# A change to a kernel

A Trainium2 kernel in Tile. Each change is traced through the code before it is run; then its result is given, and at the end why.

## The inputs

From the reference program:

~~~python
D_MODEL = 2048
BATCH = 1
SEQ = 256
DEPTH = 2
GRID_W = 64
CTX_LEN = 256
EPS = 1e-6
NA_HEADS = 8
NA_HEAD_DIM = 128
WIN_R = 8
WIN_C = 16
MLA_HEADS = 8
MLA_Q_RANK = 512
MLA_KV_RANK = 512
MLA_NOPE_DIM = 128
MLA_ROPE_DIM = 64
MLA_V_DIM = 128
MLA_SCALE = (MLA_NOPE_DIM + MLA_ROPE_DIM) ** -0.5
Q_BLOCK = 128
ROPE_BASE = 10000.0
DN_QK_HEADS = 16
DN_V_HEADS = 32
DN_K_DIM = 128
DN_V_DIM = 128
CONV_K = 5
CHUNK = 64
NA_WIDTH = NA_HEADS * NA_HEAD_DIM
MLA_WIDTH = MLA_HEADS * MLA_V_DIM
AB_MIX_WIDTH = NA_WIDTH + MLA_WIDTH
AB_SPLITS = (NA_WIDTH, NA_WIDTH, NA_WIDTH, MLA_Q_RANK, MLA_KV_RANK, MLA_ROPE_DIM, AB_MIX_WIDTH)
AB_IN_WIDTH = sum(AB_SPLITS)
DN_QK_WIDTH = DN_QK_HEADS * DN_K_DIM
DN_MIX_WIDTH = DN_V_HEADS * DN_V_DIM
DN_CONV_WIDTH = 2 * DN_QK_WIDTH + DN_MIX_WIDTH
DN_SPLITS = (DN_CONV_WIDTH, DN_MIX_WIDTH, 2 * DN_V_HEADS, 2 * DN_V_HEADS)
DN_IN_WIDTH = sum(DN_SPLITS)
F32 = jnp.float32
kernel_name = 'hybrid_na_mla_gdn_prefix_trunk'
def setup_inputs(seed: int = 0) -> dict:
    key = jax.random.key(seed)
    ks = iter(jax.random.split(key, 32))
    nrm = lambda shape, scale: jax.random.normal(next(ks), shape, F32) * scale
    ne, no = (DEPTH + 1) // 2, DEPTH // 2
    d = D_MODEL
    dt = jnp.exp(jax.random.uniform(next(ks), (no, 2, DN_V_HEADS), F32, minval=float(np.log(1e-3)), maxval=float(np.log(1e-1))))
    return {
        'x': nrm((BATCH, SEQ, d), 1.0),
        'c': nrm((BATCH, d), 1.0),
        'ctx': nrm((BATCH, CTX_LEN, d), 1.0),
        'c_ctx': nrm((d,), 1.0),
        'ab_w_mod': nrm((ne, d, 3 * d), d ** -0.5),
        'ab_b_mod': nrm((ne, 3 * d), 0.02),
        'ab_norm': 1.0 + nrm((ne, d), 0.1),
        'ab_w_in': nrm((ne, d, AB_IN_WIDTH), d ** -0.5),
        'ab_rpb': nrm((ne, NA_HEADS, 2 * WIN_R - 1, 2 * WIN_C - 1), 0.5),
        'ab_q_norm': 1.0 + nrm((ne, MLA_Q_RANK), 0.1),
        'ab_w_qb': nrm((ne, MLA_Q_RANK, MLA_HEADS * (MLA_NOPE_DIM + MLA_ROPE_DIM)), MLA_Q_RANK ** -0.5),
        'ab_kv_norm': 1.0 + nrm((ne, MLA_KV_RANK), 0.1),
        'ab_w_kvb': nrm((ne, MLA_KV_RANK, MLA_HEADS * (MLA_NOPE_DIM + MLA_V_DIM)), MLA_KV_RANK ** -0.5),
        'ab_w_out': nrm((ne, AB_MIX_WIDTH, d), AB_MIX_WIDTH ** -0.5),
        'dn_w_mod': nrm((no, d, 3 * d), d ** -0.5),
        'dn_b_mod': nrm((no, 3 * d), 0.02),
        'dn_norm': 1.0 + nrm((no, d), 0.1),
        'dn_w_in': nrm((no, d, DN_IN_WIDTH), d ** -0.5),
        'dn_conv': nrm((no, CONV_K, DN_CONV_WIDTH), CONV_K ** -0.5),
        'dn_a_log': jnp.log(jax.random.uniform(next(ks), (no, 2, DN_V_HEADS), F32, minval=1.0, maxval=16.0)),
        'dn_dt_bias': dt + jnp.log(-jnp.expm1(-dt)),
        'dn_o_norm': 1.0 + nrm((no, DN_V_DIM), 0.1),
        'dn_w_out': nrm((no, DN_MIX_WIDTH, d), DN_MIX_WIDTH ** -0.5),
        'final_norm': 1.0 + nrm((d,), 0.1),
    }
def setup_inputs(seed=0):
    import zlib
    import numpy as np
    out = dict(_drawn_inputs(seed))
    spreads = {}
    factors = {'ab_b_mod': 3.918,
     'ab_q_norm': 8.0,
     'ab_kv_norm': 4.017,
     'ab_rpb': 3.858,
     'dn_b_mod': 4.105}
    for name, (base, spread) in spreads.items():
        noise = np.random.default_rng([zlib.crc32(name.encode()), seed]).standard_normal(out[name].shape)
        drawn = base * np.exp(spread * noise) if base else spread * noise
        out[name] = __import__('jax').numpy.asarray(drawn.astype(out[name].dtype))
    for name, factor in factors.items():
        out[name] = (out[name] * factor).astype(out[name].dtype)
    return out
~~~

## The kernel

This version passes the check below. Parts that the changes do not touch are left out, as marked.

~~~python
import math
from contextlib import ExitStack, nullcontext
import concourse.bass as bass
import concourse.tile as tile
from concourse import mybir
from concourse._compat import with_exitstack
F32 = mybir.dt.float32
F32R = mybir.dt.float32r
AF = mybir.ActivationFunctionType
ALU = mybir.AluOpType
AX = mybir.AxisListType
PSUM = bass.MemoryType.PSUM
D = 2048
KT = 16
S = 256
T = 512
EPS = 1e-6
NA_SCALE = 128 ** -0.5
MLA_SCALE = 192 ** -0.5
NEG = -1.0e30
@with_exitstack
def trunk_kernel(ctx: ExitStack, tc: tile.TileContext, g):
    nc = tc.nc
    V, A, PE, P = nc.vector, nc.scalar, nc.tensor, nc.gpsimd
    const = ctx.enter_context(tc.tile_pool(name="const", bufs=1))
    wp = ctx.enter_context(tc.tile_pool(name="wp", bufs=2))
    big = ctx.enter_context(tc.tile_pool(name="big", bufs=1))
    dram = ctx.enter_context(tc.tile_pool(name="dram", bufs=1, space=bass.MemoryType.DRAM))
    mmp = ctx.enter_context(tc.tile_pool(name="mmp", bufs=2, space=PSUM))
    def mm_tile():
        return mmp.tile([128, T], F32, name="mm", tag="mm")
    def scratch(name, shape):
        return dram.tile(shape, F32, name=name, tag=name)
    def cst(name, shape, src=None):
        t = const.tile(shape, F32, name=name, tag=name)
        if src is not None:
            nc.scalar.dma_start(t, src)
        return t
    cc = cst("cc", [128, KT, 2], g["cond"])
    ident = cst("ident", [128, 128], g["ident"])
    ones = cst("ones", [128, 128])
    V.memset(ones, 1.0)
    half = cst("half", [128, 4])
    V.memset(half, -0.5)
    root = cst("root", [128, 4])
    V.memset(root, 0.5)
    epsv = cst("epsv", [128, 4])
    V.memset(epsv, EPS)
    vecs = cst("vecs", [128, 16 * 3 + 8 + 48 * 2 + 1], g["vecs"])
    ab_gain, dn_gain, f_gain = vecs[:, 0:16], vecs[:, 16:32], vecs[:, 32:48]
    q_gain, kv_gain = vecs[:, 48:52], vecs[:, 52:56]
    ab_bmod, dn_bmod = vecs[:, 56:104], vecs[:, 104:152]
    o_gain = vecs[:, 152:153]
    mods = [cst(f"mod{l}", [128, 48, 2]) for l in range(2)]
    Am = [cst(f"Am{l}", [128, KT, 2]) for l in range(2)]
    def load_raw(src, n=1024):
        raw = wp.tile([128, 1024], F32, name="raw", tag="raw", bufs=4)
        nc.sync.dma_start(raw[:, :n], src)
        return raw
    def split(raw, m=1024):
        hi = wp.tile([128, 1024], F32R, name="whi", tag="whi", bufs=3)
        lo = wp.tile([128, 1024], F32R, name="wlo", tag="wlo", bufs=3)
        A.copy(hi[:, :m], raw[:, :m])
        V.tensor_tensor(lo[:, :m], raw[:, :m], hi[:, :m].bitcast(F32), op=ALU.subtract)
        return hi, lo
    def load_split(src, n=2048):
        return [split(load_raw(src[:, c:min(n, c + 1024)], min(1024, n - c)), min(1024, n - c))
                for c in range(0, n, 1024)]
    def dense(ps, w, off, kt, xh, xl, k0=0, sl=slice(0, T), first=True, last=True):
        for k in range(kt):
            c = off + k * 128
            wh, wl = w[c // 1024]
            c = slice(c % 1024, c % 1024 + 128)
            PE.matmul(ps, wh[:, c], xh[:, k0 + k, sl], start=first and k == 0, stop=False)
            PE.matmul(ps, wh[:, c], xl[:, k0 + k, sl], start=False, stop=False)
            end = PE.matmul(ps, wl[:, c], xh[:, k0 + k, sl], start=False, stop=last and k == kt - 1)
        return end.ins
    def dense2(ps, w, off, kt, x, k0=0, first=True, last=True):
        p2 = ps.rearrange("p (c s) -> p c s", c=2)
        for k in range(kt):
            c = off + k * 128
            wh, wl = w[c // 1024]
            c = slice(c % 1024, c % 1024 + 128)
            start, stop = first and k == 0, last and k == kt - 1
            if stop:
                PE.matmul(p2[:, 0], wl[:, c], x[:, 0, k0 + k], start=False, stop=False)
            PE.matmul(p2, wh[:, c], x[:, :, k0 + k], start=start, stop=stop)
            if not stop:
                PE.matmul(p2[:, 0], wl[:, c], x[:, 0, k0 + k], start=False, stop=False)
    def sliced(wsrc, units, k0, n, xh, xl, pst, first, last):
        m = 128 * n
        raw = wp.tile([128, 1024], F32, name="raw", tag="raw", bufs=4)
        for e in range(2):
            nc.sync.dma_start(raw[:, m * e:m * e + m], wsrc[units[e]][:, 128 * k0:128 * k0 + m])
        w = split(raw, 2 * m)
        for e in range(2):
            dense(pst[e], [w], m * e, n, xh, xl, k0=k0, first=first, last=last)
    mod_loads = []
    def adaln(l, ps, pm, tp, order, bufs=3, after=None):
        wm, bmod, gain = ((g["ab_wm"], ab_bmod, ab_gain), (g["dn_wm"], dn_bmod, dn_gain))[l]
        for f0, n in order:
            ch, m = f0 // 4, 128 * n
            pmod = ps.tile([128, 512], F32, name="pmod", tag=pm[0], bufs=1)
            for kg in range(4):
# ... lines 105 to 107 left out
                if half == 0:
                    raw = [tp.tile([128, 1024], F32, name="mraw", tag="mraw", bufs=bufs) for _ in range(4 * m // w)]
# ... lines 110 to 121 left out
            acc = tp.tile([128, 512], F32, name="macc", tag="mraw", bufs=bufs)
            V.tensor_copy(acc[:, :m], pmod[:, :m])
            pt = ps.tile([128, 4, 128], F32, name="pmt", tag=pm[1], bufs=1)
# ... lines 125 to 135 left out
    def adaln_lanes(l, ps, pm, tp, chunks, after=None):
        wm, bmod, gain = ((g["ab_wm"], ab_bmod, ab_gain), (g["dn_wm"], dn_bmod, dn_gain))[l]
        for ch in chunks:
            acc = tp.tile([128, 2, 512], F32, name="lacc", tag="lacc", bufs=1)
            for kg in range(4):
                for i in range(2):
                    raw = tp.tile([128, 2, 512], F32, name="mraw", tag="mraw", bufs=3)
                    with tc.issue_after(after) if after else nullcontext():
                        nc.sync.dma_start(raw, wm[ch, kg].rearrange("p (q c) -> p q c", q=4)[:, 2 * i:2 * i + 2])
                    for q in range(2):
                        k = 4 * kg + 2 * i + q
                        for s in range(2):
                            if k == 0:
                                V.tensor_scalar(acc[:, s], raw[:, q], cond[:, k, s:s + 1], None, op0=ALU.mult)
                            else:
                                V.scalar_tensor_tensor(acc[:, s], raw[:, q], cond[:, k, s:s + 1], acc[:, s],
                                                       op0=ALU.mult, op1=ALU.add)
                    if i == 0 or kg < 3:
                        yield
            pt = ps.tile([128, 4, 2], F32, name="pml", tag=pm, bufs=1)
            for j in range(4):
                for s in range(2):
                    PE.matmul(pt[:, j, s:s + 1], acc[:, s, j * 128:j * 128 + 128], ones[:, 0:1], start=True, stop=True)
            f = slice(4 * ch, 4 * ch + 4)
            md = mods[l][:, f]
            V.tensor_tensor(md, pt, bmod[:, f].unsqueeze(2).broadcast_to([128, 4, 2]), op=ALU.add)
            if 4 <= ch < 8:
                f = slice(4 * ch - 16, 4 * ch - 12)
                V.tensor_scalar(Am[l][:, f], md, 1.0, None, op0=ALU.add)
                V.tensor_tensor(Am[l][:, f], Am[l][:, f], gain[:, f].unsqueeze(2).broadcast_to([128, 4, 2]), op=ALU.mult)
            yield
    def steps(it, n=1000):
        for _ in range(n):
            if next(it, it) is it:
                break
    def rstd_bcast(squares, nb, dim, ps, tag, tp, sq_tag="sq"):
        ss = ps.tile([128, 4], F32, name="ss", tag=tag, bufs=1)
        for tb in range(nb):
            for i, t in enumerate(squares[tb]):
                PE.matmul(ss[:, tb:tb + 1], t, ones[:, 0:1], start=i == 0, stop=i == len(squares[tb]) - 1)
        ms = tp.tile([128, 4], F32, name="ms", tag="ms")
        V.tensor_scalar(ms[:, :nb], ss[:, :nb], 1.0 / dim, EPS, op0=ALU.mult, op1=ALU.add)
        rs = tp.tile([128, 4], F32, name="rs", tag="rs")
        P.tensor_tensor(rs[:, :nb], ms[:, :nb], half[:, :nb], op=ALU.pow)
        dg = tp.tile([128, 4, 128], F32, name="dg", tag=sq_tag)
        rb = ps.tile([128, 512], F32, name="rb", tag=tag, bufs=1)
        for tb in range(nb):
            V.tensor_scalar(dg[:, tb], ident, rs[:, tb:tb + 1], None, op0=ALU.mult)
            PE.matmul(rb[:, tb * 128:(tb + 1) * 128], ones, dg[:, tb], start=True, stop=True)
        return rb
    def blocks_of(*tiles, n=T):
        return [[t[:, c:c + 128] for t in tiles] for c in range(0, n, 128)]
    def add_squares(acc, srcs, first, tp, n=T, sq_tag="sq", last=False):
        sq = acc if first else tp.tile([128, T], F32, name="sq", tag=sq_tag)
        m = n // len(srcs)
        for i, x in enumerate(srcs):
            A.activation(sq[:, i * m:(i + 1) * m], x, AF.Square)
        if not first and not last:
            V.tensor_tensor(acc[:, :n], acc[:, :n], sq[:, :n], op=ALU.add)
        return sq
    def modulate(l, src, rb, hh, hl, tp, ks=range(KT)):
        for k in ks:
            h = tp.tile([128, T], F32, name="mh", tag="mh", bufs=3)
# ... lines 199 to 210 left out
    def parts_tile(name):
        return big.tile([128, 2, KT, T], F32R, name=name, tag="hx")
    hx = parts_tile("hx")
    hh, hl = hx[:, 0], hx[:, 1]
    x1d = scratch("x1d", [128, KT, S])
    wab = g["ab_w"]
    abx = tc.alloc_tile_pool(name="abx", bufs=1)
    cond = abx.tile([128, KT, 32], F32, name="cond", tag="cond")
    xA = abx.tile([128, KT, S], F32, name="xA", tag="xA")
    xB = abx.tile([128, KT, S], F32, name="xB", tag="xB")
    NS, NP, MB = 16, 4, 7
    TR = 2
    with tc.tile_pool(name="s0", bufs=2) as tp, tc.tile_pool(name="s0p", bufs=1, space=PSUM) as ps:
        V.memset(cond, 0.0)
        A.activation(cond[:, :, 0:2], cc, AF.Silu)
        xs = ((xA, g["xT"]), (xB, g["cT"]))
        for j in range(0, KT, 4):
            for x, src in xs:
                nc.sync.dma_start(x[:, j:j + 4], src[:, j:j + 4])
        xq = tp.tile([128, 6, 4, S], F32, name="xq", tag="zs", bufs=1)
        sums = [xq[:, 0], xq[:, 1]]
        for j in range(0, KT, 4):
            for i, (x, _) in enumerate(xs):
                sq = xq[:, i if j == 0 else 2 + (j // 2 + i) % 4]
                A.activation(sq, x[:, j:j + 4], AF.Square)
                if j > 0:
                    V.tensor_tensor(sums[i], sums[i], sq, op=ALU.add)
        for t in sums:
            V.tensor_tensor(t[:, 0:2], t[:, 0:2], t[:, 2:4], op=ALU.add)
            V.tensor_tensor(t[:, 0], t[:, 0], t[:, 1], op=ALU.add)
        rb = rstd_bcast([b for t in sums for b in blocks_of(t[:, 0], n=S)], 4, D, ps, "pz3", tp)
        rbs = tp.tile([128, T], F32, name="rbs", tag="rbs", bufs=1)
        V.tensor_copy(rbs, rb)
        pz = [ps.tile([128, T], F32, name=f"pz{i}", tag=f"pz{i}") for i in range(NP)]
        zs = tp.tile([128, NS - NP, T], F32, name="zs", tag="zs", bufs=1)
        GROUPS = [(0, 1), (1, 1), (2, 2),(4,2),(6,2), (8, 4), (12, 4)]
        def mods_of(j):
            k0, n = GROUPS[j]
            return adaln(0, ps, ("pmod", "aux"), tp, [(k0, n), (16 + k0, n)], bufs=MB)
        def modulate_of(j, r=rbs):
            k0, n = GROUPS[j]
            modulate(0, lambda k, s: (xA, xB)[s][:, k], r, hh, hl, tp, range(k0, k0 + n))
# ... lines 253 to 270 left out
        go = [abx.tile([128, KT, S], F32, name="goA", tag="xA"), abx.tile([128, KT, S], F32, name="goB", tag="xB")]
# ... lines 272 to 275 left out
    with tc.tile_pool(name="ab", bufs=2, reuse_waits="tile") as tp, \
            tc.tile_pool(name="abp", bufs=2, space=PSUM, reuse_waits="tile") as ps:
        u, last_mm = NS, None
        mr = tc.alloc_tile_pool(name="mr", bufs=2)
        def later(pool, parts, after=None):
            for l, chunks, lanes in parts:
                if lanes:
                    yield from adaln_lanes(l, ps, "pm", pool, chunks, after)
                else:
                    yield from adaln(l, ps, ("pm", "pm"), pool, [(4 * ch, 4) for ch in chunks], after=after)
        ahead, pace = later(mr, ((0, range(8, 12), 1), (1, (0, 1), 1))), 1
        def unit(xh, xl, src=None):
            nonlocal u, last_mm
            if src is None:
                src = wab[u]
                u += 1
            p = mm_tile()
            for c in range(0, 2048, 1024):
                last_mm = dense(p, load_split(src[:, c:c + 1024], 1024), 0, 8, xh, xl, k0=c // 128, first=c == 0, last=c > 0)
                steps(ahead, pace)
            return p
# ... lines 297 to 300 left out
        def parts(src, name, n=T, scale=1.0, pool=None, bufs=1):
            t = (pool or tp).tile([128, 2, n], F32R, name=name, tag=name, bufs=bufs)
            both(t[:, 0], t[:, 1], src, scale)
            return t
        def both(hi, lo, src, scale=1.0):
            if scale == 1.0:
                A.copy(hi, src)
                V.tensor_tensor(lo, src, hi.bitcast(F32), op=ALU.subtract)
            else:
                A.mul(hi, src, scale)
                V.scalar_tensor_tensor(lo, src, scale, hi.bitcast(F32), op0=ALU.mult, op1=ALU.subtract)
        def product(ps, a, b, first, last):
            for i, (x, y) in enumerate(((0, 0), (0, 1), (1, 0))):
                PE.matmul(ps, a(x), b(y), start=first and i == 0, stop=last and i == 2)
        def attend(qT, kT, vT, h, bias=None, rope=None):
            pv = ps.tile([128, 4, 128], F32, name="pv", tag="tr", bufs=TR)
            for b in range(4):
                PE.transpose(pv[:, b], vT[:, b * 128:(b + 1) * 128], ident)
            vt = parts(pv.rearrange("p b d -> p (b d)"), "vt")
            po = ps.tile([128, T], F32, name="po", tag="st", bufs=1)
            for s in range(2):
                nk = 4 if s == 0 else 2
                c0 = 0 if s == 0 else S
                N = nk * 128
                PT = tp.tile([128, 2, 4, S], F32R, name="PT", tag="PT", bufs=1)
                for qb in range(2):
                    q0 = s * S + qb * 128
                    sp = ps.tile([128, T], F32, name="sp", tag="sp")
                    product(sp[:, :N], lambda i: qT[:, i, q0:q0 + 128], lambda i: kT[:, i, c0:T], True, rope is None)
                    if rope is not None:
                        qr, kr = rope
                        product(sp[:, :N], lambda i: qr[i][:, q0:q0 + 128], lambda i: kr[i][:, c0:T], False, True)
                    if s == 0 and bias is not None:
                        V.tensor_tensor(sp[:, :S], sp[:, :S], bias[:, qb], op=ALU.add)
                    mx = tp.tile([128, 1], F32, name="mx", tag="mx")
                    V.tensor_reduce(mx, sp[:, :N], axis=AX.X, op=ALU.max, negate=True)
                    pr = tp.tile([128, T], F32, name="pr", tag="pr")
                    sm = tp.tile([128, 1], F32, name="sm", tag="sm")
                    A.activation(pr[:, :N], sp[:, :N], AF.Exp, bias=mx, accum_out=sm)
                    rc = tp.tile([128, 1], F32, name="rc", tag="rc")
                    V.reciprocal(rc, sm)
                    V.tensor_scalar(pr[:, :N], pr[:, :N], rc, None, op0=ALU.mult)
                    pt = ps.tile([128, 4, 128], F32, name="pt", tag="tr", bufs=TR)
                    for b in range(nk):
                        PE.transpose(pt[:, b], pr[:, b * 128:(b + 1) * 128], ident)
                    qs = slice(qb * 128, (qb + 1) * 128)
                    both(PT[:, 0, :nk, qs], PT[:, 1, :nk, qs], pt[:, :nk])
                for b in range(nk):
                    c = (b if s == 0 else 2 + b) * 128
                    product(po[:, s * S:(s + 1) * S], lambda i: vt[:, i, c:c + 128], lambda i: PT[:, i, b],
                            b == 0, b == nk - 1)
                V.tensor_tensor(go[s][:, h], po[:, s * S:(s + 1) * S], go[s][:, h], op=ALU.mult)
        def keep(p, name):
            t = tp.tile([128, T], F32, name=name, tag=name, bufs=1)
            A.copy(t, p)
            return t
        def na_head(h):
            bias = tp.tile([128, 2, S], F32, name="bias", tag="bias")
            nc.sync.dma_start(bias, g["rpb"][h])
            qT = parts(unit(hh, hl), "qT", scale=NA_SCALE)
            kT = parts(unit(hh, hl), "kT")
            vT = keep(unit(hh, hl), "vT")
            return qT, kT, vT, h, bias
# ... lines 364 to 368 left out
        cr = tc.alloc_tile_pool(name="cr", bufs=1, reuse_waits="tile")
        craw = cr.tile([128, 8, T], F32, name="craw", tag="craw")
        rbl = []
        rbl2 = tp.tile([128, 2, T], F32, name="rbl", tag="vt", bufs=1)
# ... lines 373 to 381 left out
        rt = tp.tile([128, 2 * S + 128], F32, name="ropet", tag="ropet", bufs=1)
        nc.scalar.dma_start(rt, g["ropet"])
        cosT, sinT, perm = rt[:, :S], rt[:, S:2 * S], rt[:, 2 * S:]
        def roped(p, scale, parts_of):
            out = tp.tile([128, T], F32, name="rope", tag="rope", bufs=1)
# ... lines 387 to 390 left out
            pp = ps.tile([128, S], F32, name="pp", tag="tr", bufs=TR)
            PE.matmul(pp, perm, out[:, :S], start=True, stop=True)
            t = tp.tile([128, S], F32, name="rtmp", tag="mtmp")
            V.tensor_tensor(t, pp, sinT, op=ALU.mult)
            V.tensor_tensor(out[:, :S], out[:, :S], cosT, op=ALU.mult)
            V.tensor_tensor(out[:, :S], out[:, :S], t, op=ALU.add)
            for r, hi, lo in parts_of:
                both(hi, lo, out[r])
        kr = tp.tile([128, 2, T], F32R, name="kr", tag="kr", bufs=1)
        roped(krp, 1.0, [(slice(0, 128), kr[:, 0], kr[:, 1])])
        na7 = na_head(7)
        cx = parts_tile("cx")
        ch, qr = cx[:, 0], cx[:, 1]
        for i, gain in enumerate((q_gain, kv_gain)):
            for k in range(4):
                j = 4 * i + k
                V.scalar_tensor_tensor(craw[:, j], craw[:, j], gain[:, k:k + 1], rbl[i], op0=ALU.mult, op1=ALU.mult)
                A.copy(ch[:, j], craw[:, j])
                V.tensor_tensor(ch[:, 8 + j], craw[:, j], ch[:, j].bitcast(F32), op=ALU.subtract)
        cr.release()
        mr = tc.alloc_tile_pool(name="mr2", bufs=2, reuse_waits="tile")
        ahead = later(mr, ((1, (2, 3, 8), 0),))
        rows = slice(0, 64), slice(64, 128)
        attend(*na7)
        w = load_split(g["ab_wqr"])
        for j in range(4):
            p = mm_tile()
            dense(p, w, j * 512, 4, ch, ch[:, 8:])
            for e in range(2):
                A.activation(qr[rows[1 - e], 4 * j + 2 * e:4 * j + 2 * e + 2],
                             ones[rows[1 - e], 0:1].unsqueeze(2).broadcast_to([64, 2, T]), AF.Copy, scale=0.0)
            roped(p, MLA_SCALE, [(rows[e], *[qr[rows[e], 4 * j + 2 * e + i] for i in range(2)]) for e in range(2)])
        for h in range(8):
            w = load_split(g["ab_wb"][h], 1536)
            o = []
            for j, (k0, name, sc) in enumerate(((0, "qT", MLA_SCALE), (4, "kT", 1.0), (4, "vT", 1.0))):
                p = mm_tile()
                last_mm = dense(p, w, j * 512, 4, ch, ch[:, 8:], k0)
                o.append(keep(p, name) if name == "vT" else parts(p, name, scale=sc))
            steps(ahead, 1)
            attend(*o, 8 + h, None, ([qr[:, 2 * h + i] for i in range(2)], [kr[:, i] for i in range(2)]))
        steps(ahead)
        steps(later(mr, ((1, (9,), 0),), last_mm))
        pace = 0
        gx = parts_tile("gx")
        gh, gl = gx[:, 0], gx[:, 1]
        for k in range(KT):
            for s in range(2):
                sl = slice(s * S, (s + 1) * S)
                A.copy(gh[:, k, sl], go[s][:, k])
                V.tensor_tensor(gl[:, k, sl], go[s][:, k], gh[:, k, sl].bitcast(F32), op=ALU.subtract)
        x1 = [abx.tile([128, KT, S], F32, name="x1A", tag="xA"), abx.tile([128, KT, S], F32, name="x1B", tag="xB")]
        qacc = tp.tile([128, T], F32, name="qacc", tag="rope", bufs=1)
        for j in range(KT):
            xr = tp.tile([128, T], F32, name="xr", tag="pr")
# ... lines 446 to 448 left out
            if j == 0:
                ahead, pace = later(mr, ((1, (4, 5, 6, 7), 1),), last_mm), 1
            for s in range(2):
                sl = slice(s * S, (s + 1) * S)
# ... lines 453 to 458 left out
        ahead = later(mr, ((1, (10, 11), 0),), last_mm)
# ... lines 460 to 466 left out
    dnp = ctx.enter_context(tc.tile_pool(name="dnp", bufs=1, reuse_waits="tile"))
    def dcst(name, shape, src=None):
        t = dnp.tile(shape, F32, name=name, tag=name)
        if src is not None:
            nc.sync.dma_start(t, src)
        return t
    side = dnp.tile([128, 3, 64], F32R, name="side", tag="side")
    idr = dnp.tile([128, 128], F32R, name="idr", tag="idr")
# ... lines 475 to 479 left out
    DW = g["dn_w"]
    U_BA, U_K, U_Q, U_Z, U_V = 0, 1, 17, 33, 65
# ... lines 482 to 487 left out
    def dunit(u, sl):
        w = load_split(DW[u])
        p = mm_tile()
        n = sl.stop - sl.start
        dense(p[:, :n], w, 0, KT, hh, hl, sl=sl)
        return p[:, :n]
    turn = {}
    def alt(name, shape):
        turn[name] = 1 - turn.get(name, 1)
        return vp.tile(shape, F32, name=name, tag=f"{name}{turn[name]}", bufs=1)
    def conv_begin(p, ch, out, x):
        x = x[:, :p.shape[-1]]
        A.copy(x, p)
        A.activation(out, p, AF.Copy, scale=taps[:, ch, 2:3])
        return x
    def conv_taps(x, ch, out, which):
        p3 = x.rearrange("p (s t) -> p s t", t=S)
        o3 = out.rearrange("p (s t) -> p s t", t=S)
        for t in which:
            d = t - 2
            i0, i1 = max(0, -d), S - max(0, d)
            V.scalar_tensor_tensor(o3[:, :, i0:i1], p3[:, :, i0 + d:i1 + d], taps[:, ch, t:t + 1], o3[:, :, i0:i1],
                                   op0=ALU.mult, op1=ALU.add)
    def pair(t):
        return slice(0, 4, 3) if t == 0 else slice(1, 3)
    def tile_act(dst, src, func, halves):
        for st in range(dst.shape[-1] // 128):
            d, c = dst[:, st * 128:(st + 1) * 128], src[:, st // 2 * S:st // 2 * S + S]
            if halves:
                A.activation(d.rearrange("p (b h i) -> p b h i", b=2, h=2),
                             c.rearrange("p (c b i) -> p b c i", c=4, b=2)[:, :, pair(st % 2)], func)
            else:
                A.activation(d.rearrange("p (h i) -> p h i", h=2),
                             c.rearrange("p (c i) -> p c i", c=4)[:, pair(st % 2)], func)
    def by_pair(dst, src):
        A.copy(dst.rearrange("p s (h b i) -> p s b h i", h=2, b=2), src.rearrange("p s (b h i) -> p s b h i", b=2, h=2))
    def by_chunk(dst, src):
        for b in range(2):
            for h in range(2):
                nc.sync.dma_start(dst[64 * h + 32 * b:64 * h + 32 * b + 32], src[quad(b, h)])
    def quad(b, h):
        q = 2 * b + h
        return slice(32 * q, 32 * q + 32)
    FULL, XS = slice(0, T), slice(0, S)
    vp = ctx.enter_context(tc.tile_pool(name="vp", bufs=2, reuse_waits="tile"))
    def conv_silu(u, sl, ch, halves):
        return conv_of(dunit(u, sl), ch, halves)
    def conv_of(p, ch, halves):
        n = p.shape[-1]
        acc = vp.tile([128, T], F32, name="acc", tag="acc")[:, :n]
        conv_taps(conv_begin(p, ch, acc, alt("cin", [128, T])), ch, acc, (1, 3, 0, 4))
        ac2 = alt("ac2", [128, T])[:, :n]
        tile_act(ac2, acc, AF.Silu, halves)
        return ac2
    v_of, x_of, xp_of = {}, {}, {}
    def project(u, p):
        for i in range(p.shape[-1] // 128):
            x = x_of[u].rearrange("p (c i) -> p c i", c=4)[:, pair(i % 2)]
            V.scalar_tensor_tensor(x, p[:, i * 128:i * 128 + 128].rearrange("p (h i) -> p h i", h=2),
                                   mods[1][:, 32 + u, 0:1], x, op0=ALU.mult, op1=ALU.add)
    with tc.tile_pool(name="dn", bufs=2, reuse_waits="tile") as tp, \
            tc.tile_pool(name="dnps", bufs=2, space=PSUM, reuse_waits="tile") as ps:
        gst = tp.tile([128, 2, 16, 4, 2], F32, name="gst", tag="QKm", bufs=1)
        km = tp.tile([128, 1024], F32, name="km", tag="kq0", bufs=1)
        bst = km[:, 0:256].rearrange("p (u a k s h) -> p u a k s h", u=8, a=2, k=2, s=4)
        kinv, knorm = [km[:, c:c + 64].rearrange("p (k s) -> p k s", s=4) for c in (256, 320)]
        vnorm = tp.tile([128, 16, 4], F32, name="vnorm", tag="vnorm", bufs=1)
        qeps = tp.tile([128, 16, 2], F32, name="qeps", tag="qeps", bufs=1)
        cons = tp.tile([128, 1792], F32, name="cons", tag="sp", bufs=1)[:, :1600]
        nc.sync.dma_start(cons, g["dnc"])
        ch = cons[:, 0:768].rearrange("p (a n) -> p a n", a=6)
# ... lines 559 to 562 left out
        bg = vp.tile([128, T], F32, name="bg", tag="acc")
        t1 = vp.tile([128, T], F32, name="t1", tag="acc")
        t2 = tp.tile([128, T], F32, name="t2", tag="rhs")
        nea = tp.tile([128, 1], F32, name="nea", tag="nea", bufs=1)
        hi = slice(64, 128)
        A.activation(bg[:64], p[:64], AF.Sigmoid)
        A.activation(t1[hi], p[hi], AF.Identity, bias=ad[hi, 1:2])
        A.activation(t2[hi], t1[hi], AF.Abs)
        A.activation(t2[hi], t2[hi], AF.Exp, scale=-1.0)
        A.activation(t2[hi], t2[hi], AF.Ln, bias=1.0)
        V.scalar_tensor_tensor(t1[hi], t1[hi], 0.0, t2[hi], op0=ALU.max, op1=ALU.add)
        A.activation(nea[hi], ad[hi, 0:1], AF.Exp)
        V.tensor_scalar(bg[hi], t1[hi], nea[hi], -1.0, op0=ALU.mult, op1=ALU.mult)
        pb = ps.tile([128, 4, 128], F32, name="pb", tag="ks")
        bgp = alt("ac2", [128, T])
        tile_act(bgp, bg, AF.Copy, True)
        for st in range(4):
# ... lines 580 to 586 left out
        pgt = ps.tile([128, 2, 128], F32, name="pgt", tag="ks")
        for d in range(2):
            PE.matmul(pgt[:, d], gfl[:, d], cum[:, d], start=True, stop=True)
        gts = tp.tile([128, 2, 2, 128], F32R, name="gts", tag="X", bufs=1)
        gcol = [tp.tile([128, 8, 64], F32R, name=f"gcol{d}", tag="rhs") for d in range(2)]
        grow = [tp.tile([128, 2, 128], F32R, name=f"grow{d}", tag=f"ghl{d}", bufs=1) for d in range(2)]
# ... lines 593 to 599 left out
        def load_sums(kh):
            for d in range(2):
                src = sums[d][8 * kh:8 * kh + 8]
                for h in range(2):
                    nc.sync.dma_start(grow[d][32:48, kh % 2].bitcast(F32).rearrange("r (b h i) -> r h b i", b=2, h=2)[:, h],
                                      src.rearrange("u (x h b i) -> (u x) h b i", x=2, h=2, b=2)[:, h])
                nc.sync.dma_start(gcol[d][0:4].bitcast(F32), src.rearrange("u (r i) -> r u i", r=4))
        for d in range(2):
            pg = ps.tile([128, 4, 128], F32, name="pg", tag="ks")
# ... lines 609 to 618 left out
        def head(kh):
            sg, k2 = kh // 2, kh % 2
            nrm = tp.tile([128, 4], F32, name="nrm", tag="nrm")
# ... lines 622 to 626 left out
            pt = ps.tile([128, 4, 128], F32, name="ptk", tag="ks")
            for st in range(4):
                PE.transpose(pt[:, st], ack[:, st * 128:(st + 1) * 128], ident)
            junk = tp.tile([128, 128], F32, name="junk", tag="qtok", bufs=1)
# ... lines 631 to 636 left out
            ss = ps.tile([128, 2], F32, name="qss", tag="tr", bufs=1)
# ... lines 638 to 640 left out
            sp = tp.tile([128, 1792], F32, name="sp", tag="sp", bufs=1)
            kq = sp[:, 0:768].rearrange("p (s t) -> p s t", s=6)
            ktok = sp[:, 768:1280].rearrange("p (s t) -> p s t", s=4)
            AT = sp[:, 1280:1792].rearrange("p (a t h i) -> p a t h i", a=2, t=2, h=2)
# ... lines 645 to 652 left out
            for d, c, n in ((0, 0, 4), (1, 2, 4), (1, 1, 2)):
                pd = ps.tile([128, 512], F32, name="pd", tag="xu")[:, :128 * n].rearrange("p (u i) -> p u i", i=64)
                PE.matmul(pd, idr, side[:, c].unsqueeze(1).broadcast_to([128, 2 * n, 64]), start=True, stop=False)
                PE.matmul(pd, grow[d][:, kh % 2], gcol[d][:, :2 * n], start=False, stop=True)
                DTs.append(tp.tile([128, n, 2, 64], F32, name="DT", tag="DT") if n == 4 else
                           tp.tile([128, n, 2, 64], F32, name="DTo", tag="DTo", bufs=1))
                A.activation(DTs[-1].rearrange("p s h i -> p (s h) i"), pd, AF.Exp, scale=-1.0 if c == 2 else 1.0)
            yield
            if k2 == 0:
                NTs[sg] = tp.tile([128, 2, 2, 4, 2, 64], F32, name="NT", tag=f"NT{sg % 3}", bufs=1)
            kk = ps.tile([128, 4, 128], F32, name="kk", tag="kk", bufs=1)
# ... lines 664 to 679 left out
        def inverse(sg):
            NTu = NTs[sg].rearrange("p a k s h i -> p (a k s h) i")
            U = tp.tile([128, 2, 32, 64], F32, name="U", tag="U", bufs=1)
            X = tp.tile([128, 32, 32], F32, name="X", tag="X", bufs=1)
            L = tp.tile([128, 32, 32], F32, name="L", tag="L", bufs=1)
# ... lines 685 to 691 left out
            bt = tp.tile([128, 2, 8, 2], F32, name="bt", tag="bt", bufs=1)
# ... lines 693 to 695 left out
            bv = tp.tile([128, 32], F32, name="bv", tag="bv", bufs=1)
# ... lines 697 to 699 left out
            for k in range(31):
                rows, cols = slice(k + 1, 32), slice(0, k + 1)
                n, m = 31 - k, k + 1
                o = tp.tile([128, 16 * 16], F32, name="outer", tag="outer")[:, :n * m].rearrange("p (n m) -> p n m", n=n)
# ... lines 704 to 713 left out
            def left(d):
                px = ps.tile([128, 16, 32], F32, name="px", tag="xu")
                for u in range(16):
                    for h in range(2):
                        r1, r2 = quad(0, h), quad(1, h)
                        PE.matmul(px[r2, u], NTu[r1, 16 * d + u, hi], U[r1, 1, 16 * d + u, lo], start=True, stop=True,
                                  tile_position=(r1.start, r2.start))
                Xs = tp.tile([128, 16, 32], F32, name="Xs", tag="Xs")
                A.mul(Xs[64:128], px[64:128], -1.0)
                return Xs
# ... lines 724 to 727 left out
            pu = [ps.tile([128, 16, 32], F32, name="pu", tag="xu") for _ in range(2)]
# ... lines 729 to 746 left out
        ZH = 13
        def zunits(kh):
            zt = tp.tile([128, 2, S], F32, name="zt", tag="zt", bufs=1)
            for j in range(2):
                tile_act(zt[:, j], dunit(U_Z + 2 * kh + j, XS), AF.Silu, False)
                yield
            nc.sync.dma_start(spz[kh], zt)
        def mix(main, filler, n):
            for i, _ in enumerate(main):
                if i % n == n - 1:
                    next(filler, None)
        def chain(*parts):
            for p in parts:
                yield from p
# ... lines 761 to 774 left out
        def v_tiles(kh):
            if kh < 3:
                room[kh] = V_AT(kh)
            vx = room[kh % 3]
            vc = tp.tile([128, 512], F32, name="vc", tag="rhs")
            v_of[kh] = [t.rearrange("p (t e v) -> p t e v", t=2, e=2) for t in (vx, vc)]
            return v_of[kh]
        def v_store(kh, j, pv):
            for st, t in enumerate(v_of[kh]):
                for i in range(2):
                    A.activation(t[:, i, j], pv[:, 2 * st + i], AF.Copy, scale=vnorm[:, kh, 2 * st + i:2 * st + i + 1])
        def values(kh):
            v_tiles(kh)
            for j in range(2):
                ac2 = conv_silu(U_V + 2 * kh + j, FULL, 32 + 2 * kh + j, False)
                pv = ps.tile([128, 4, 128], F32, name="pvv", tag="tr", bufs=1)
                for st in range(4):
                    PE.transpose(pv[:, st], ac2[:, st * 128:(st + 1) * 128], ident)
                v_store(kh, j, pv)
                yield
        def V_AT(k):
            if k == 2:
                return tp.tile([128, 512], F32, name="vx2", tag="zt", bufs=1)
            if k == 0:
                room["a"] = tp.tile([128, 2048], F32, name="ra", tag="NT2", bufs=1)
            return room["a"][:, 512 * k:512 * k + 512]
        room = {}
# ... lines 802 to 820 left out
        FS = [(0, 0), (1, 0), (1, 1), (0, 1)]
        class Head:
            pass
        def cut(t, i, shape):
            n = math.prod(shape)
            v = t[:, i * n:i * n + n]
            return v.rearrange("p (a b c) -> p a b c", a=shape[0], b=shape[1]) if len(shape) == 3 else \
                v.rearrange("p (a b) -> p a b", a=shape[0])
        def pair_of(at, shape):
            return [cut(room[t], i, shape) for t, i in at]
        for n, tag, size in (("b", "NT0", 2048), ("c", "NT1", 2048), ("e", "U", 4096), ("f", "sp", 1792), ("g", "kq0", 1024),
                             ("h", "DTo", 256)):
            room[n] = tp.tile([128, size], F32, name="r" + n, tag=tag, bufs=1)
        B, Q = [2, 4, 128], [2, 2, 128]
# ... lines 835 to 838 left out
        kq = [pair_of((("g", 0), ("g", 1)), [4, 128]),
              [tp.tile([128, 2, 128], F32, name="kq1", tag=t, bufs=1) for t in ("QKm", "qtok")]]
        kt = [pair_of((("f", 4), ("f", 5)), [2, 128]),
              [tp.tile([128, 2, 128], F32, name="kt1", tag=t, bufs=1) for t in ("ghl0", "ghl1")]]
# ... lines 843 to 845 left out
        Rs = vp.tile([128, T], F32, name="R", tag="cin1", bufs=1)
        Rs = [cut(Rs, i, [2, 128]) for i in range(2)]
        vh = vp.tile([128, T], F32R, name="vh", tag="ac21", bufs=1)
        vss = [[cut(vh, i, [2, 128]), tp.tile([128, 2, 128], F32R, name="vl", tag="outer")] for i in range(2)]
        tail_e = room["e"][:, 3072:].rearrange("p (a b) -> p a b", a=4)
        ksp = tp.tile([128, 2, 2, 2, 128], F32R, name="ksp", tag="X", bufs=1)
        vns = pair_of((("f", 6), ("h", 0)), [2, 128])
        def blocks(dst, src):
            nc.sync.dma_start(dst[0:64, :, :, 0:64], src[0:64])
            for a in range(2):
                nc.sync.dma_start(dst[64:128, a, :, 64:128], src[64:128, 1 - a])
        def load(kh, s):
            o = Head()
            o.s, o.kh = s, kh
            n = 4 if s == 0 else 2
            o.kq, o.kt = kq[s][kh % 2], kt[s][kh % 2]
            nc.sync.dma_start(o.kq, spk[kh][:, 512 * s:512 * s + 128 * n].rearrange("p (s t) -> p s t", t=128))
            nc.sync.dma_start(o.kt, spt[kh][:, 256 * s:256 * s + 256].rearrange("p (s t) -> p s t", t=128))
            u0 = (kh % 2) * 8 + s * 4
            o.ub = zb[s][kh % 2]
            blocks(o.ub, spu[kh // 2][:, :, u0:u0 + 4])
            if s == 0:
                o.ab = zb[2][kh % 2]
                blocks(o.ab, spt[kh][:, 512:1024].rearrange("p (a u i) -> p a u i", a=2, i=64))
                o.ot = ots[kh % 2]
            return o
        def split_keys(o):
            h, l = ksp[:, o.s, 0], ksp[:, o.s, 1]
            A.copy(h, o.kt)
            P.tensor_tensor(l, o.kt, h.bitcast(F32), op=ALU.subtract)
        def step(o, n):
# ... lines 877 to 881 left out
            R = o.v[:, t]
            if n == 0:
                split_keys(o)
            pks = ps.tile([128, 4, 128], F32, name="pks", tag=("xu", "kk")[s], bufs=2 - s)
            if not first:
# ... lines 887 to 891 left out
                R = Rs[s]
# ... lines 893 to 899 left out
            ptr = ps.tile([128, 4, 128], F32, name="ptr", tag="ks")
# ... lines 901 to 914 left out
            if not last:
                p0 = pks[:, 2:4] if s == 1 else ps.tile([128, 2, 128], F32, name="psu", tag="xu")
# ... lines 917 to 940 left out
        ngain = tp.tile([128, 1], F32, name="ngain", tag="ngain", bufs=1)
        V.tensor_scalar(ngain, o_gain, -1.0, None, op0=ALU.mult)
        def finish(o):
            ot = o.ot
            nrm = tp.tile([128, 4], F32, name="nrm", tag="nrm")
            rn = tp.tile([128, 4], F32, name="rn", tag="rn")
# ... lines 947 to 956 left out
            of = ot.rearrange("p t h v -> p (t h) v")
            V.tensor_tensor(of, of, rn.unsqueeze(2).broadcast_to([128, 4, 128]), op=ALU.mult)
            yield
            po = ps.tile([128, 2, 2, 128], F32, name="pot", tag="tr", bufs=1)
# ... lines 961 to 968 left out
        NE = 8
        W = [DW[u][:, c:c + 1024] for u in range(U_V + 2, U_V + 32) for c in (0, 1024)]
        NV = len(W)
        wo_order = [(u, c) for u in range(NE) for c in range(3)]
        W += [g["dn_wo"][u][:, 1024 * c:1024 * c + 1024] for u, c in wo_order]
        raws, wt = [], []
        def hi():
            j = len(wt)
            if j < len(W):
                while len(raws) < min(len(W), j + 3):
                    raws.append(load_raw(W[len(raws)]))
                h = wp.tile([128, 1024], F32R, name="whi", tag="whi", bufs=3)
                A.copy(h, raws[j])
                wt.append([h])
        def lo():
            j = len(wt) - 1
            if len(wt[j]) == 1:
                h = wt[j][0]
                w = wp.tile([128, 1024], F32R, name="wlo", tag="wlo", bufs=3)
                V.tensor_tensor(w, raws[j], h.bitcast(F32), op=ALU.subtract)
                wt[j].append(w)
        def tile_mm(p, j, k0, xh, xl, sl, first, last):
            for k in range(8):
                if sl is XS:
                    dense2(p, [tuple(wt[j])], 128 * k, 1, gx, k0=k0 + k, first=first and k == 0, last=last and k == 7)
                    yield
                    continue
                dense(p, [tuple(wt[j])], 128 * k, 1, xh, xl, k0=k0 + k, sl=sl, first=first and k == 0, last=last and k == 7)
                yield
        class Unit:
            pass
        def nothing():
            return iter(())
        vq = []
        def value_unit(q):
            o = Unit()
            o.kh, o.j = 1 + q // 2, q % 2
            o.ch = 32 + 2 * o.kh + o.j
            o.p = mm_tile()
            if o.j == 0:
                v_tiles(o.kh)
            return o
        def take(it, n):
            for _ in range(n):
                if next(it, it) is it:
                    return
# ... lines 1015 to 1017 left out
        def gate(k, n, go=None):
            if go is None:
                go = (tp.tile([128, 4, S], F32, name="gin", tag="L", bufs=1) if k // 4 % 2 else tail_e)[:, :n]
                nc.sync.dma_start(go, god[:, k:k + n])
            A.copy(gh[:, k:k + n], go)
            P.tensor_tensor(gl[:, k:k + n], go, gh[:, k:k + n].bitcast(F32), op=ALU.subtract)
        def residual(u, p):
            if u % 2 == 0:
                xo = vp.tile([128, 2, S], F32, name="xo", tag=("acc", "acc", "ac20", "cin0")[u // 2], bufs=(2, 2, 1, 1)[u // 2])
                nc.sync.dma_start(xo, x1d[:, u:u + 2])
                xp_of[u // 2] = xo
                for e in range(2):
                    x_of[u + e] = xo[:, e]
            project(u, p)
        def early():
            done = None
            for i, (u, c) in enumerate(wo_order):
                if c == 0:
                    p = mm_tile()
                for k, _ in enumerate(tile_mm(p, NV + i, 8 * c, gh, gl, XS, c == 0, c == 2)):
                    if done and k == 4:
                        residual(*done)
                        done = None
                    yield
                if c == 2:
                    done = u, p
            residual(*done)
        cs, xs, fins = {}, {}, {}
        cs[0] = load(0, 1)
        order = tc.manual_schedule(engines={mybir.EngineType.PE, mybir.EngineType.DVE, mybir.EngineType.Activation})
        order.__enter__()
# ... lines 1049 to 1051 left out
        GATES = {56: (0, 4, 8), 57: (12, 16), 58: (20,), 66: (24,)}
        LAG = 6
        fins = nothing()
        for st in range(-2, 64 + LAG):
            i, n = st // 4, st % 4
            j, m = (st - LAG) // 4, (st - LAG) % 4
            if n == 0 and i < 16:
                cs[i].v = v_of[i][1]
                cs[i].St = tp.tile([128, 2, 2, 128], F32, name="St", tag=("DT", "DT", "Xs")[i % 3])
                if i < 15:
                    cs[i + 1] = load(i + 1, 1)
            if m == 0:
                if -1 <= j < 15:
                    xs[j + 1] = load(j + 1, 0)
                    xs[j + 1].v, xs[j + 1].St = v_of[j + 1][0], cs[j + 1].St
                if j >= 0:
# ... lines 1068 to 1071 left out
            X = step(xs[j], m) if j >= 0 else nothing()
            C = step(cs[i], n) if 0 <= i < 16 else nothing()
# ... lines 1074 to 1082 left out
            if prev is not None and st % 2 == 0:
                acc = vp.tile([128, T], F32, name="acc", tag="acc")
                x = conv_begin(prev.p, prev.ch, acc, vp.tile([128, T], F32, name="cin", tag="cin0", bufs=1))
            elif prev is not None:
                ac2 = vp.tile([128, T], F32, name="ac2", tag="ac20", bufs=1)
# ... lines 1088 to 1102 left out
            if prev is not None and st % 2 == 1:
                pv = ps.tile([128, 4, 128], F32, name="pvv", tag="tr", bufs=1)
# ... lines 1105 to 1117 left out
            take(X, 1)
            if x is not None and prev is not None and st % 2 == 0:
                conv_taps(x, prev.ch, acc, (0, 4))
            if m == 2:
                take(fins, 1)
            if vals and st % 2 == 1:
                prev = cur
            for k in GATES.get(st, ()):
# ... lines 1126 to 1134 left out
        xo = tp.tile([128, KT - NE, S], F32, name="xr", tag="NT2", bufs=1)
        nc.sync.dma_start(xo, x1d[:, NE:])
        for u in range(NE, KT):
            x_of[u] = xo[:, u - NE]
            xp_of[u // 2] = xo[:, u // 2 * 2 - NE:u // 2 * 2 - NE + 2]
        qacc = tp.tile([128, T], F32, name="qacc", tag="DT")
        i = 0
        for u in [v for e in range(KT - NE) for v in (e, NE + e)]:
            k0 = 24 if u < NE else 0
            w = load_split(g["dn_wo"][u][:, 128 * k0:], 4096 - 128 * k0)
            p = mm_tile() if i % 2 else ps.tile([128, T], F32, name="mm2", tag="ks")
# ... lines 1146 to 1159 left out
def _layout(inputs):
# ... lines 1161 to 1163 left out
    def fm(a):
        return np.ascontiguousarray(a.T.reshape(-1, 128, a.shape[0]).transpose(1, 0, 2))
    def units(w, kt=None):
        K, C = w.shape
        return np.ascontiguousarray(w.reshape(K // 128, 128, C // 128, 128).transpose(2, 1, 0, 3)).reshape(C // 128, 128, K)
    def vec(v):
        return v.reshape(-1, 128).T
    r["xT"], r["cT"] = fm(f("x")[0]), fm(f("ctx")[0])
    cond = np.empty((128, KT, 2), np.float32)
# ... lines 1173 to 1238 left out
def _program(arrays):
    import concourse.bacc as _bacc
    import concourse.tile as _tile
    nc = _bacc.Bacc("TRN2", target_bir_lowering=False, num_devices=1)
    g = {n: nc.dram_tensor(n, a.shape, F32, kind="ExternalInput").ap() for n, a in arrays.items()}
    g["out"] = nc.dram_tensor("out", (128, KT, S), F32, kind="ExternalOutput").ap()
    with _tile.TileContext(nc, schedule_with_timeline_sim=True) as tc:
        trunk_kernel(tc, g)
    return nc
def kernel(**inputs):
    import numpy as np
    from concourse.bass_utils import run_bass_kernel_spmd as _run
    arrays = _layout(inputs)
    nc = _program(arrays)
    r = _run(nc, [arrays], core_ids=[0])
    o = np.asarray(r.results[0]["out"])
    return np.ascontiguousarray(o.transpose(2, 1, 0)).reshape(1, S, D)
~~~

## The check

Each version is built for the chip and then run in the instruction-level simulator with its race detector on. The run must end, and the outputs must be finite and agree with the reference within bounds. A version can fail by a data race, a semaphore race, a deadlock, NaN or inf, wrong values, a read of memory that it has not written, or a refusal by the build. The simulator fills memory that was never written with NaN and refuses most reads of bytes that still belong to an earlier tile. Tile gives a tile its slot at its first write; tiles of one tag take their slots in the order in which the code first writes them, while other ready work may be reordered; a deadlock over slots is found when the kernel is built. The race detector takes semaphore waits and drains, with what follows from them, as order. Queue order serves between TensorE's matmuls and transposes, except in the row-tile case below; on another engine it does not order a compute instruction's write after an earlier compute instruction's read, whatever the distance. It also counts as data races, when nothing orders them, two engines on one PSUM bank and 32-partition quadrant, reads included; two matmuls from different row tiles of one tiling mode into one bank and quadrant; and two Pool instructions in which different Q7 cores both read or both write the same 16 partitions, the cores being counted from each operand's start partition. A wait on an engine's compute instruction covers its earlier compute instructions. Most reads of SBUF or PSUM bytes last written under another tensor's name are refused, padding included.

## Change 1, to the kernel above

~~~diff
--- before.py
+++ after.py
@@ -52,6 +52,7 @@
     ab_bmod, dn_bmod = vecs[:, 56:104], vecs[:, 104:152]
     o_gain = vecs[:, 152:153]
     mods = [cst(f"mod{l}", [128, 48, 2]) for l in range(2)]
+    cond1 = cst("cond1", [128, KT, 1])
     Am = [cst(f"Am{l}", [128, KT, 2]) for l in range(2)]
     def load_raw(src, n=1024):
         raw = wp.tile([128, 1024], F32, name="raw", tag="raw", bufs=4)
@@ -164,6 +165,32 @@
                 V.tensor_scalar(Am[l][:, f], md, 1.0, None, op0=ALU.add)
                 V.tensor_tensor(Am[l][:, f], Am[l][:, f], gain[:, f].unsqueeze(2).broadcast_to([128, 4, 2]), op=ALU.mult)
             yield
+    def lanes(l, chunks, acc_of, cnd, n, pt_of):
+        wm, bmod = ((g["ab_wm"], ab_bmod), (g["dn_wm"], dn_bmod))[l]
+        tiles = [(ch, t) for ch in chunks for t in range(8)]
+        load = lambda ch, t: load_raw(wm[ch, t // 2][:, t % 2 * 1024:t % 2 * 1024 + 1024])
+        ahead = load(*tiles[0])
+        yield
+        for i, (ch, t) in enumerate(tiles):
+            raw, ahead = ahead, load(*tiles[i + 1]) if i + 1 < len(tiles) else None
+            if t == 0:
+                acc = acc_of(ch)
+            for q in range(2):
+                k = 2 * t + q
+                for e in range(n):
+                    x = raw[:, 512 * q:512 * q + 512]
+                    if k == 0:
+                        V.tensor_scalar(acc[e], x, cnd[:, k, e:e + 1], None, op0=ALU.mult)
+                    else:
+                        V.scalar_tensor_tensor(acc[e], x, cnd[:, k, e:e + 1], acc[e], op0=ALU.mult, op1=ALU.add)
+            yield
+            if t == 7:
+                pt = pt_of(n)
+                for j in range(4):
+                    for e in range(n):
+                        PE.matmul(pt[:, j, e:e + 1], acc[e][:, j * 128:j * 128 + 128], ones[:, 0:1], start=True, stop=True)
+                f = slice(4 * ch, 4 * ch + 4)
+                V.tensor_tensor(mods[l][:, f, :n], pt, bmod[:, f].unsqueeze(2).broadcast_to([128, 4, n]), op=ALU.add)
     def steps(it, n=1000):
         for _ in range(n):
             if next(it, it) is it:
@@ -223,6 +250,7 @@
     with tc.tile_pool(name="s0", bufs=2) as tp, tc.tile_pool(name="s0p", bufs=1, space=PSUM) as ps:
         V.memset(cond, 0.0)
         A.activation(cond[:, :, 0:2], cc, AF.Silu)
+        A.copy(cond1, cond[:, :, 0:1])
         xs = ((xA, g["xT"]), (xB, g["cT"]))
         for j in range(0, KT, 4):
             for x, src in xs:
@@ -409,7 +437,7 @@
                 V.tensor_tensor(ch[:, 8 + j], craw[:, j], ch[:, j].bitcast(F32), op=ALU.subtract)
         cr.release()
         mr = tc.alloc_tile_pool(name="mr2", bufs=2, reuse_waits="tile")
-        ahead = later(mr, ((1, (2, 3, 8), 0),))
+        ahead = later(mr, ((1, (2, 3), 0),))
         rows = slice(0, 64), slice(64, 128)
         attend(*na7)
         w = load_split(g["ab_wqr"])
@@ -430,7 +458,6 @@
             steps(ahead, 1)
             attend(*o, 8 + h, None, ([qr[:, 2 * h + i] for i in range(2)], [kr[:, i] for i in range(2)]))
         steps(ahead)
-        steps(later(mr, ((1, (9,), 0),), last_mm))
         pace = 0
         gx = parts_tile("gx")
         gh, gl = gx[:, 0], gx[:, 1]
@@ -972,10 +999,11 @@
         wo_order = [(u, c) for u in range(NE) for c in range(3)]
         W += [g["dn_wo"][u][:, 1024 * c:1024 * c + 1024] for u, c in wo_order]
         raws, wt = [], []
+        depth = 3
         def hi():
             j = len(wt)
             if j < len(W):
-                while len(raws) < min(len(W), j + 3):
+                while len(raws) < min(len(W), j + depth):
                     raws.append(load_raw(W[len(raws)]))
                 h = wp.tile([128, 1024], F32R, name="whi", tag="whi", bufs=3)
                 A.copy(h, raws[j])
@@ -1051,6 +1079,8 @@
         outs = early()
         GATES = {56: (0, 4, 8), 57: (12, 16), 58: (20,), 66: (24,)}
         LAG = 6
+        gates = lanes(1, (8, 9), lambda ch: [room["e"][:, 3072 + 512 * (ch % 2):3584 + 512 * (ch % 2)]], cond1, 1,
+                      lambda n: ps.tile([128, 4, n], F32, name="pml", tag="tr", bufs=1))
         fins = nothing()
         for st in range(-2, 64 + LAG):
             i, n = st // 4, st % 4
@@ -1122,6 +1152,10 @@
                 take(fins, 1)
             if vals and st % 2 == 1:
                 prev = cur
+            if st == 3:
+                depth = 2
+            if 4 <= st < 56:
+                depth = 2 if next(gates, 0) is None else 3
             for k in GATES.get(st, ()):
                 gate(k, 4)
             if st == 68:
~~~

### Trace

1. The hunks, in order.
- `cond1`: new const tile [128, 16, 1], 64 B per partition.
- `lanes`: new generator; loads through tag "raw" (`bufs=4`), accumulates on VectorE into `acc`, four matmuls into `pt`, writes `mods[l][:, f, :n]`.
- `A.copy(cond1, cond[:, :, 0:1])` in pool s0.
- `later(...)` drops chunk 8; the call for chunk 9 with `last_mm` is removed.
- `depth` replaces the constant 3 in `hi()`.
- `gates = lanes(1, (8, 9), ...)`: `acc` in `room["e"][:, 3072:3584]` (ch 8) and `[:, 3584:4096]` (ch 9); `pt` on PSUM tag "tr", `bufs=1`.
- Main loop: `depth = 2` at st 3, one `next(gates, 0)` per step for 4 <= st < 56.

2. `cond1`. `cond` is memset, then columns 0:2 get Silu; the copy reads column 0, written. `cond1` is in `const`, so it outlives `abx`. As a scalar, `cnd[:, k, 0:1]` is an fp32 [128, 1] SBUF operand, legal on VectorE. Closed by the copy line.

3. Removed blocks. Chunks 8 and 9 of layer 1 are `mods[1][:, 32:40]`. The printed reader of that range is `project`: `mods[1][:, 32 + u, 0:1]`, column 0 only. `Am` is touched for `4 <= ch < 8` only. The removed call carried `tc.issue_after(after)`-style ordering, a NoSync edge, and its own tiles in `mr2`; Tile regenerates all data waits. Columns [32:40, 1] are now never written; no printed line reads them, and lines 1146 to 1159 are left out.

4. Generator timing. A bare `yield` returns None; exhaustion returns 0.
- st 4: load tile 0, yield.
- st 5: i=0, load tile 1, k=0,1. Then i = st − 5.
- st 12: i=7, load tile 8, k=14,15 of ch 8, yield.
- st 13: matmuls and `mods[1][:, 32:36, 0]`; then i=8 (ch 9, k=0,1).
- st 20: i=15, no load. st 21: `mods[1][:, 36:40, 0]`, exhaustion, `depth = 3`.
`early()` uses weights NV + i with NV = 60 and needs `gate`, first run at st 56, so `residual` follows the writes at st 13 and 21. Program order closes this read.

5. Layout. `adaln_lanes` takes `wm[ch, kg]` as `(q c)`, q=4, rows `2*i:2*i+2`, k = 4kg + 2i + q. Here kg = t//2, columns `t%2*1024` plus 512q, k = 2t + q = 4(t//2) + 2(t%2) + q. For t=5, q=1: kg=2, block 3, k=11 both ways. k=0 overwrites `acc` with `tensor_scalar`. Each matmul has `start=True, stop=True` on its own column `pt[:, j, 0:1]`; a later start clears bits, not data, per the Trainium skill, PSUM page. Operands: fp32 lhsT [128,128], moving [128,1], one PSUM input on the final add. Values equal the lane form.

6. Does "raw" run out of slots? Four slots, first written in code order and here also released in that order: allocation n needs n−4 released. `hi()` for weight j ensures raws up to j+depth−1; raw j is read by `hi` and then `lo`. With depth 3 up to st 3, the last `hi` at index j0 has loaded j0+1, j0+2. At st 3 depth becomes 2. The calls of `hi` and `lo` in the loop are left out; W has 84 entries, 60 of them for 30 value units of two halves, and the `st % 2` logic points to one `hi` per step. With one per step, let a = j0+2:
- st 4: hi(j0+1) needs len ≥ j0+3, already met, no load. Then G0.
- st 5: hi(a) loads a+1. Then G1; G0 consumed.
- st 6: hi(a+1) loads a+2. Then G2; G1 consumed.
Allocation order: a−1, a, G0, a+1, G1, a+2, G2, a+3. G0 needs a−3 free (read at st ≤ 3 or by its `lo`). a+1 needs a−2. G1 needs a−1, split at st 4. a+2 needs a, whose `hi` ran at st 5; its `lo` must come before the next `hi`, since `lo` takes `len(wt) - 1`. G2 needs G0, consumed at st 5. a+3 needs a+1, split at st 6. Each slot's readers are traced before the new load, so no cycle forms even under `manual_schedule` order. With depth 3 kept, the count would be one higher; the `st == 3` line removes that. Two `hi` calls in one step only put more weights between gate tiles: G(n+1) could then be followed by two weights, and the fourth allocation after G(n+1) still comes after its consumption one step later only if at most three loads fall between; two weights plus G(n+2) is three. It holds. At st 21 depth returns to 3 after the last gate tile was consumed at st 20.

7. PSUM tag "tr". `pml` is allocated, written by four matmuls and read by one VectorE add within a single `next`. Does another "tr" tile stay live across the step end? `pvv` is allocated on odd st earlier in the loop body; `pot` in `finish` advances by `take(fins, 1)`. Their last readers are left out. If one were split across the end of st 13 or 21 (n=1; j,m = 1,3 and 3,3), the single slot would give a cycle under the manual order. The two already share one slot in interleaved code, which requires each to finish before the next is written; nothing printed shows a holder across the step end. No new bank: [128,4,1] pads to the same bank.

8. Is `room["e"][:, 3072:4096]` free during st 5 to 21? `tail_e = room["e"][:, 3072:]` is written by `gate` for even `k // 4`, from st 56; Tile orders that DMA after the matmul reads of `acc`. The block buffers have `B = [2, 4, 128]`, 1024 elements; `zb` has three pairs, six blocks, plus `ots` and `room["a"]` past 1024. The placement lines 835 to 845 are left out. Rooms b and c hold 2 blocks each, e holds 4, a holds 1024 beyond the two `V_AT` cuts. Six `zb` blocks plus two `Q` buffers (512 each) is 7168 elements; b, c and e[0:3072] give 2048 + 2048 + 3072 = 7168, with a's spare on top. Further, `tail_e` is overwritten at st 56 while `load` and `step` run to st 69, with zero off-diagonal blocks that `blocks` never rewrites; a live buffer there would be destroyed by `gate(0, 4)`. The range is therefore free of step state. The first write is under the tile's own name "re", before any read; ch 9 uses the other half, so its k=0 write does not touch what the ch 8 matmuls read.

9. Neighbours on VectorE. The new `scalar_tensor_tensor` has both SBUF inputs and the scalar starting at partition 0, so it is not the two-quadrant form that the Trainium skill, VectorE page, lists as a hang. The chain on `acc` is same-engine read-after-write, for which Tile emits the waits. All readers of the recycled raw slots are tracked tiles.

10. Space. SBUF grows by 64 B in `const`; the total cannot be formed, and growth is small.

11. Weighing. No printed line produces a fault. The riskiest new accesses are the extra "raw" allocations, closed by `if st == 3: depth = 2` and the count in step 6, and `acc` in the tail of "re", closed by `tail_e` being first needed at st 56. What remains possible is a slot cycle on "raw" or "tr" through unseen lines, then an unwritten column 1 of `mods[1]`. The version is expected to pass.

Verdict before the run: it passes the check (chance of passing: 72 in 100).

### Result

The version passed the check. It also gave the right result on a Trainium2 chip.

## Why change 1 passed

A near version deadlocked:

~~~text
DeadlockException: Deadlock detected!
Tile xr_23635 (needed by I-23636, InstDMACopy from kernel.py::1171) is waiting for a slot of tag 'NT2' of pool 'dn' (bufs=1); all of that tag's slots are held by ra_16467.
Tile pvv_19095 (needed by I-19096, InstMatmult from kernel.py::1137) is waiting for a slot of tag 'tr' of pool 'dnps' (bufs=1); all of that tag's slots are held by pml_19042.
Tile raw_19368 (needed by I-19369, InstDMACopy from kernel.py::59) is waiting for a slot of tag 'raw' (without tag= or offset=, a tile's tag is its name) of pool 'wp' (bufs=4); all of that tag's slots are held by raw_19066, raw_19167, raw_19169, raw_19266.
[cut]
~~~

From that version to this one:

~~~diff
--- before.py
+++ after.py
@@ -190,5 +190,4 @@
                     for e in range(n):
                         PE.matmul(pt[:, j, e:e + 1], acc[e][:, j * 128:j * 128 + 128], ones[:, 0:1], start=True, stop=True)
-                yield
                 f = slice(4 * ch, 4 * ch + 4)
                 V.tensor_tensor(mods[l][:, f, :n], pt, bmod[:, f].unsqueeze(2).broadcast_to([128, 4, n]), op=ALU.add)
~~~

The tightest place was the single PSUM slot of tag "tr" (`bufs=1`), which `pml` now shares with `pvv` and `pot` inside `tc.manual_schedule`. The rule comes from the code and the message: a tile keeps its slot until its last reader ends, and the PE, DVE and Activation orders are fixed as traced. In `lanes`, `pt = pt_of(n)`, the four matmuls and `V.tensor_tensor(mods[l][:, f, :n], pt, ...)` have no `yield` between them, so `pml` is written and read before the next "tr" tile is traced.

The near version had a `yield` before that add. The message names the result: `pvv_19095` waits for "tr", "held by pml_19042". By count, chunk 8 holds the slot from the end of st 13 to the end of st 14. Chunk 9 slips one step and holds it from st 22 to the end of st 23. `pvv` is allocated on odd steps, so st 23 is likely the place. Its matmul I-19096 then stalls the PE order, and the add likely sits on VectorE behind work that needs later PE results; the message does not name that link. The waits on "raw" and "NT2" are likely consequences. A deadlock found at build gives no program, so nothing reached a chip.

The trace in hindsight. Step 7 decided it: `pml` is written and read "within a single `next`", exactly what the near version broke. Step 11 ranked "raw" and the tail of "re" as riskiest, although the near version failed on "tr". One detail in step 8 is false: "`load` and `step` run to st 69". `step` does; the last printed `load` has j = 14, m = 0, so st 62, still after st 56. A second, smaller slip in step 8: only lines 835 to 838 and 843 to 845 are left out; the `kq` and `kt` lines between them are printed and do not cut from `room["e"]`. Step 6 guessed one `hi` per step, step 8 guessed the buffer placement, and steps 3 and 7 rested on left-out readers. The result settles the consequences, not the guesses themselves: no slot cycle, no harmful overlap in "re", no harm from unwritten column 1. Step 6's claim about depth 3 is not run.

To carry over. When a generator stepped inside a manually ordered loop takes a tile from a shared `bufs=1` tag, check whether a `yield` lies between its first write and its last read, and if one does, count which steps allocate that tag in between.
